# A change to a kernel

A Trainium2 kernel in raw Bass. Each change is traced through the code before it is run; then its result is given, and at the end why.

## The inputs

From the reference program:

~~~python
D_MODEL = 1024
BATCH = 1
SEQ = 256
DEPTH = 2
N_EVEN = (DEPTH + 1) // 2
N_ODD = DEPTH // 2
D_A = D_MODEL // 2
D_B = D_MODEL // 2
CONV_A = 31
CONV_B = 3
D_IN_EVEN = 2 * D_A + 3 * D_B
D_RNN = D_MODEL
RNN_BLOCK = 256
RNN_HEADS = D_RNN // RNN_BLOCK
CONV_C = 4
LRU_C = 8.0
N_EXPERTS = 16
N_EXPERT_GROUPS = 4
EXPERTS_PER_GROUP = N_EXPERTS // N_EXPERT_GROUPS
TOP_K = 2
D_EXPERT = D_MODEL
MOE_BLOCK = 128
LN_EPS = 1e-5
ALPHA = (2.0 * DEPTH) ** 0.25
BETA = (8.0 * DEPTH) ** -0.25
HEAD_DIM = 64
A_HEADS = 4
IDX_HEADS = 8
IDX_DIM = 64
DSA_TOPK_MAX = 256
DSA_IDX_SCALE = (IDX_HEADS ** -0.5) * (IDX_DIM ** -0.5)
B_HEADS = 4
MOBA_BLOCK = 256
MOBA_TOPK = 3
MOBA_Q_CHUNK = 64
C_HEADS = 8
Q_BLOCK = 128
D_FF = 2816
ROPE_THETA = 10000.0
RMS_EPS = 1e-6
A_WIDTH = A_HEADS * HEAD_DIM
B_WIDTH = B_HEADS * HEAD_DIM
C_WIDTH = C_HEADS * HEAD_DIM
MIX_WIDTH = A_WIDTH + B_WIDTH + C_WIDTH
IN_WIDTH = sum(IN_SIZES)
_drawn_inputs = setup_inputs
def setup_inputs(seed=0):
    out = dict(first_inputs(seed))
    for name, value in second_inputs(seed + 1).items():
        if name != "x":
            out[name + "_2"] = value
    return out
def setup_inputs(seed=0):
    import zlib
    import numpy as np
    out = dict(_drawn_inputs(seed))
    spreads = {}
    factors = {'even_a_ln_g': 2.682,
     'even_a_ln_b': 2.754,
     'odd_b_gate_a': 7.209,
     'odd_b_gate_x': 6.414,
     'a_q_norm_2': 6.952,
     'a_k_norm_2': 7.623,
     'b_q_norm_2': 7.714,
     'b_k_norm_2': 7.604,
     'c_q_norm_2': 6.119,
     'c_k_norm_2': 6.311}
    for name, (base, spread) in spreads.items():
        noise = np.random.default_rng([zlib.crc32(name.encode()), seed]).standard_normal(out[name].shape)
        drawn = base * np.exp(spread * noise) if base else spread * noise
        out[name] = __import__('jax').numpy.asarray(drawn.astype(out[name].dtype))
    for name, factor in factors.items():
        out[name] = (out[name] * factor).astype(out[name].dtype)
    return out
~~~

## The kernel

This version passes the check below. Parts that the changes do not touch are left out, as marked.

~~~python
from contextlib import ExitStack
import concourse.bass as bass
from concourse import mybir
ALU = mybir.AluOpType
ACT = mybir.ActivationFunctionType
AX = mybir.AxisListType.X
F32 = mybir.dt.float32
F32R = mybir.dt.float32r
I32 = mybir.dt.int32
P = 128
SEQ = 256
TB = SEQ // P
D = 1024
KC = D // P
SLOT = 2048
RAW_SLOTS = 6
SPLIT_SLOTS = 3
# ... lines 18 to 23 left out
CONV_A = 31
CONV_B = 3
EVEN_IN = 2560
CONV_C = 4
# ... lines 28 to 30 left out
EVEN_GROUPS = (0, 1, 3, 4, 2)
# ... lines 32 to 37 left out
CAP = 64
ROUNDS = SEQ // CAP
MOE_ROWS = 4
# ... lines 41 to 46 left out
MOE_OWN = 3
# ... lines 48 to 51 left out
MOE_SLOTS = MOE_XT_AT + 1
# ... lines 53 to 57 left out
HD = 64
# ... lines 59 to 62 left out
AQ, AK, AV, IQ, IK, IW, BQ, BK, BV, CQ, CK, CV, CF, CG = (
    0, 256, 320, 384, 896, 960, 968, 1224, 1480, 1736, 2248, 2760, 3272, 3280)
NORM_REGIONS = ((AQ, 5), (BQ, 8), (CQ, 16))
NORM_FIRST = (0, 5, 13)
# ... lines 67 to 78 left out
OUT_CHUNKS = KC // 2
C_EVEN_IN = 0
C_EVEN_OUT = C_EVEN_IN + 2 * (EVEN_IN // 512)
C_ODD_IN = C_EVEN_OUT + OUT_CHUNKS
# ... lines 83 to 96 left out
VEC_AT = {}
# ... lines 98 to 103 left out
class N:
    def __init__(self, base, *terms):
        self.base = base + sum(r * k for r, k in terms if isinstance(r, int))
        self.terms = tuple((r, k) for r, k in terms if not isinstance(r, int))
    def __add__(self, n):
        return N(self.base + n, *self.terms)
    def __sub__(self, n):
        return self + (-n)
    def times(self, m):
        return N(self.base * m, *[(r, k * m) for r, k in self.terms])
    def plus(self, reg, k):
        if isinstance(reg, int):
            return self + reg * k
        return N(self.base, *self.terms, (reg, k))
    @property
    def v(self):
        out = self.base
        for r, k in self.terms:
            out = r * k + out
        return out
# ... lines 124 to 129 left out
def build_program(nc, A, out):
    ctx = ExitStack()
    with ctx:
        base = (nc.sbuf_base + 63) // 64 * 64
        place = [base]
        def at(name, shape, dt=F32):
            cols = 1
            for s in shape[1:]:
                cols *= s
            t = nc.alloc_sbuf_tensor_at(name, shape, dt, offset=place[0])
            place[0] += (cols * 4 + 31) // 32 * 32
            assert place[0] <= nc.sbuf_usable_end, name
            return t
# ... lines 143 to 145 left out
        raw = [at(f"raw{i}", [P, SLOT]) for i in range(RAW_SLOTS)]
        split_base = place[0]
        w_hi = [at(f"w_hi{i}", [P, SLOT], F32R) for i in range(SPLIT_SLOTS)]
        w_lo = [at(f"w_lo{i}", [P, SLOT], F32R) for i in range(SPLIT_SLOTS)]
# ... lines 150 to 152 left out
        xT_hi, xT_lo = xT_both[:, :, 0], xT_both[:, :, 1]
        ident = at("ident", [P, P])
# ... lines 155 to 161 left out
        place[0] = spare_base
# ... lines 163 to 190 left out
        region = place[0]
# ... lines 192 to 194 left out
        region1 = place[0]
        place[0] = region1
# ... lines 197 to 199 left out
        first_xT = nc.alloc_sbuf_tensor_at("first_xT", [P, 4, SEQ], F32, offset=place[0])
        ca = at("ca", [P, 4, SEQ])
        cb = at("cb", [P, 4, SEQ])
        a2 = at("a2", [P, 4, SEQ])
        an = nc.alloc_sbuf_tensor_at("an", [P, TB, D_A], F32, offset=place[0])
        taps = at("taps", [P, 4, 2, SEQ])
        vrows = [at(f"vrows{i}", [P, P]) for i in range(len(VEC_SETS))]
# ... lines 207 to 214 stand in the diff
        xrT = at("xrT", [P, KC, CONV_C - 1 + SEQ])
        after_conv = place[0]
        place[0] = at_conv
        lru_r = at("lru_r", [P, KC, SEQ])
        place[0] = after_conv
        xc = at("xc", [P, KC, SEQ])
        whole_xT = nc.alloc_sbuf_tensor_at("whole_xT", [P, KC, SEQ], F32, offset=place[0])
        lru_i = at("lru_i", [P, KC, SEQ])
        after_odd = place[0]
        place[0] = (nc.sbuf_usable_end - 2 * SLOT * 4) // 32 * 32
# ... lines 225 to 231 stand in the diff
        hid = at("hid", [P, 512])
        xe = [xe_first, at("xe1", [P, KC, 2 * CAP])]
        heT = at("heT", [P, KC, CAP])
        pickT = at("pickT", [P, SEQ])
        gslot = at("gslot", [P, 1])
        gated = Y = hid
# ... lines 238 to 241 left out
        alpha_ident = nc.alloc_sbuf_tensor_at("alpha_ident", [P, P], F32, offset=place[0])
# ... lines 243 to 255 left out
        own = [at(f"moe_own{i}", [P, MOE_ROWS * D]) for i in range(MOE_OWN)]
# ... lines 257 to 261 left out
        place[0] = region
# ... lines 263 to 273 left out
        place[0] = region
# ... lines 275 to 277 left out
        QK = at("QK", [P, TB, 2560])
# ... lines 279 to 288 left out
        place[0] = after_qkt
# ... lines 290 to 292 left out
        place[0] = after_qkt
        place[0] = after_mix
# ... lines 295 to 301 left out
        def in_proj(name, b, col, shape, dt=F32):
# ... lines 303 to 309 left out
        acc = ctx.enter_context(nc.psum_tensor("acc", [P, 4, 512], F32))
        W = ctx.enter_context(nc.psum_tensor("W", [P, 4, 512], F32))
        landed = [sem(f"landed{i}") for i in range(RAW_SLOTS)]
        hi_ready = sem("hi_ready")
        lo_ready = sem("lo_ready")
        used = sem("used")
# ... lines 316 to 325 left out
        xt_ps, xt_hi_s, xt_lo_s = sem("xt_ps"), sem("xt_hi_s"), sem("xt_lo_s")
        tm_act = sem("tm_act")
# ... lines 328 to 333 left out
        ev = {n: sem("ev_" + n) for n in ("pad", "a", "bx", "tp", "tr", "product", "summed", "conv", "back", "mv", "std", "an", "an_ps", "silu", "done")}
        od = {n: sem("od_" + n) for n in ("pad", "tp", "tr", "xc", "gates_in", "gates", "ri", "nla", "exp", "m2", "sqrt", "done", "sp", "sp2")}
        rt = {n: sem("rt_" + n) for n in ("sums", "logits", "max", "exp", "chosen", "ranks", "ready")}
        me = {n: sem("me_" + n) for n in ("xp", "pick", "ga", "xe", "pt", "pte", "sg", "h", "tr", "hT", "y", "sc")}
# ... lines 338 to 344 left out
        mx = {n: sem("mx_" + n) for n in ("in", "sq", "ss", "std", "copied", "blank", "qkp", "qkd", "dup", "qkt", "qkta", "is", "relu",
# ... lines 346 to 349 left out
        def slot_of(c):
            return c.base % RAW_SLOTS
        def split_slot(c):
            return c.base % SPLIT_SLOTS
# ... lines 354 to 379 left out
        def turned_already(call):
            if call.base < 4:
                return 2 * call.base
            l, i = divmod(call.base - 4, 4)
            return 8 + 20 * l + (0, 4, 12, 16)[i]
# ... lines 385 to 403 left out
        def relu_of(b, i):
            n = P * (b + 1)
            at0, k = (IQ, i) if b == 0 or i < 4 else (BQ, i - 4)
            each = 512 // n
            return proj[:, k // each, at0 + n * (k % each):at0 + n * (k % each + 1)]
        def rotate(eng, src_at, dst_at, heads, scratch, between=None):
            w = heads * HD
            src = proj[:, :, src_at:src_at + w].rearrange("p b (h d) -> p b h d", d=HD)
            dst = QK[:, :, dst_at:dst_at + w].rearrange("p b (h d) -> p b h d", d=HD)
# ... lines 413 to 424 left out
        def _(sp):
            def load(c, src, shape, after_moe=None):
# ... lines 427 to 431 left out
                dst = part(raw[slot_of(c)], k * n)
                if len(dst.shape) == 2:
                    dst = dst.rearrange("p (k n) -> p k n", k=k)
# ... lines 435 to 470 left out
            def fetch_rows(layer, m, first, n):
                dst = moe_ring[m % MOE_SLOTS][:].rearrange("p (k n) -> p k n", k=MOE_ROWS)
                sp.dma_start(dst[:, first:first + n], weight_rows(layer, m)[:, first:first + n]).then_inc(moe_landed[m % MOE_SLOTS], 16)
            def fetch(layer, m):
                slot = m % MOE_SLOTS
                dst = moe_ring[slot][:].rearrange("p (k n) -> p k n", k=MOE_ROWS)
# ... lines 477 to 652 left out
            def rest(c):
                pool.wait_ge(hi_ready, c + 1)
                pool.wait_ge(lo_ready, c)
                g.tensor_tensor(w_lo[c % SPLIT_SLOTS][:], raw[c % RAW_SLOTS][:], w_hi[c % SPLIT_SLOTS][:].bitcast(F32),
                                ALU.subtract).then_inc(lo_ready, 1)
# ... lines 658 to 700 left out
        def _(act):
            s = nc.scalar
            def split(c, cols=SLOT, after_moe=None):
                if after_moe is not None:
                    act.wait_ge(moe_used, MOE_LAYER * (after_moe + 1))
                act.wait_ge(landed[slot_of(c)], landed_count(c).v)
                if c.terms or c.base >= SPLIT_SLOTS:
                    act.wait_ge(used, (c - (SPLIT_SLOTS - 1)).v)
                s.activation(part(w_hi[split_slot(c)], cols), part(raw[slot_of(c)], cols), ACT.Copy).then_inc(hi_ready, 1)
            def turned(call, gain, b):
                for q in range(4):
                    act.wait_ge(xt_ps, turned_already(call) + 4 * b + q + 1)
# ... lines 713 to 715 left out
            def scaled(call, gain):
                for q in range(4):
                    act.wait_ge(xt_ps, turned_already(call) + q + 1)
# ... lines 719 to 721 left out
            def layer_norm_router(layer):
                s.activation(std[:, 0:1], onec[:], ACT.Sqrt)
                for b in range(TB):
                    for h in range(2):
                        act.wait_ge(ln_turned, 4 * layer + 2 * b + h + 1)
                        s.activation(raw_xT[:, 4 * h:4 * h + 4, b * P:(b + 1) * P],
                                     W[:, 2 * b + h, :].rearrange("p (k t) -> p k t", k=4), ACT.Copy).then_inc(ln_copied, 1)
# ... lines 729 to 739 left out
            def upper(q, src):
                s.activation(xT_hi[:, 2 * q:2 * q + 2, :], src.rearrange("p (a t) -> p a t", a=2), ACT.Copy).then_inc(xt_hi_s, 1)
            for q in range(2):
                act.wait_ge(xt_ps, q + 1)
                s.activation(first_xT[:, 2 * q:2 * q + 2, :], W[:, q, :].rearrange("p (a t) -> p a t", a=2), ACT.Copy).then_inc(ln_copied, 1)
# ... lines 745 to 749 left out
            s.activation(w_hi[1][:, 0:SLOT // 2], raw[1][:, 0:SLOT // 2], ACT.Copy).then_inc(half_hi, 1)
            s.activation(w_hi[1][:, SLOT // 2:], raw[1][:, SLOT // 2:], ACT.Copy).then_inc(hi_ready, 1)
# ... lines 752 to 756 left out
            def columns(j):
                act.wait_ge(used, C_EVEN_IN + 2 * j + 2)
                at0 = 512 * EVEN_GROUPS[j]
                for b in range(TB):
                    last = s.activation(u_even[:, b, at0:at0 + 512], W[:, (2 * j + b) % 4, :], ACT.Sigmoid if j == 1 else ACT.Copy)
                last.then_inc(tm_act, 1)
            def channels(i):
                act.wait_ge(ev["tp"], i + 1)
                for kk in range(2):
                    c = 2 * i + kk
                    dst = (aT[:, c % 4, CONV_A - 1:], bxT[:, c % 4, CONV_B - 1:], bbT[:, c % 4, :])[c // 4]
                    last = s.activation(dst, (acc[:, i] if i < 2 else W[:, i % 4])[:, kk * SEQ:(kk + 1) * SEQ], ACT.Copy)
                last.then_inc(ev["tr"], 1)
# ... lines 770 to 817 left out
            s.activation(xT_hi[:, 0:4, :], a2[:], ACT.Copy).then_inc(ev["silu"], 1)
            split(N(C_EVEN_OUT + AHEAD))
            layer_norm_router(0)
            def softplus():
                act.wait_ge(od["sp"], 1)
                s.activation(spt[:, 1, :], spt[:, 0, :], ACT.Exp, scale=-1.0)
                act.drain()
                s.activation(spt[:, 2, :], spt[:, 1, :], ACT.Ln, bias=onec[:]).then_inc(od["sp2"], 1)
            def experts(layer):
# ... lines 827 to 836 left out
                def tokens(pair, half, bank):
                    act.wait_ge(me["ga"], NE * layer + 2 * pair + half + 1)
# ... lines 839 to 844 left out
                for e in range(NE):
# ... lines 846 to 856 left out
                    s.activation(gslot[:], W[:, 1, SEQ:SEQ + 1], ACT.Copy).then_inc(me["pte"], 1)
                    act.wait_ge(me["pte"], one)
                    act.wait_ge(moe_used, MOE_LAYER * layer + MOE_CHUNKS * (e + 1))
                    s.activation(Y[:], W[:, 2, :], ACT.Copy, scale=gslot[:]).then_inc(me["y"], 1)
                with crowded(act, layer):
                    more_rounds(layer)
            def more_rounds(layer):
                o = ov[layer]
                with act.Fori(0, ROUNDS - 1) as r:
                    with act.Fori(0, NE) as e:
                        k = N(0, (r, NE), (e, 1))
                        act.wait_ge(*ov_done(o, "gathered", k))
                        s.activation(xe[0][:, :, 0:CAP], W[:, 3, :].rearrange("p (k t) -> p k t", t=CAP), ACT.Copy).then_inc(o["scalar"], 1)
# ... lines 870 to 876 left out
                        s.activation(Y[:], W[:, 2, :], ACT.Copy, scale=gslot[:]).then_inc(o["scalar"], 1)
            def whole_copies(b):
                for h in range(2):
                    act.wait_ge(xt_ps, turned_already(N(2)) + 2 * b + h + 1)
                    s.activation(whole_xT[:, 4 * h:4 * h + 4, b * P:(b + 1) * P],
                                 acc[:, 2 * b + h, :].rearrange("p (k t) -> p k t", k=4), ACT.Copy).then_inc(ln_copied, 1)
# ... lines 883 to 886 left out
            block_root(0, 0)
            block_root(0, 1)
            whole_copies(0)
            split(N(C_ODD_IN + 2))
            whole_copies(1)
            act.drain()
# ... lines 893 to 910 stand in the diff
                s.activation(lru_i[:, (i + 4) % KC, :], acc[:, i % 4, SEQ:2 * SEQ], ACT.Sigmoid, bias=vec("odd_b_gate_x", i)).then_inc(od["ri"], 1)
            def decay(h):
                own = slice(4 * h, 4 * h + 4)
                act.wait_ge(od["nla"], h + 1)
                s.activation(lru_a[:], lru_r[:, own], ACT.Exp, scale=-1.0)
                s.activation(lru_t[:], lru_r[:, own], ACT.Tanh).then_inc(od["exp"], 1)
            def gain(h):
                act.wait_ge(od["m2"], h + 1)
# ... lines 919 to 947 stand in the diff
            gelu(3)
            split(c + 11)
            layer_norm_router(1)
            experts(1)
            root_table()
            split(N(C_LAYERS))
# ... lines 954 to 964 left out
            def row_of_roots(at0):
                act.wait_ge(rm["row"], (at0 + 1).v)
                s.activation(root_row[:], acc[:, 0, 0:SEQ], ACT.Copy).then_inc(rm["row_in"], 1)
# ... lines 968 to 999 left out
            def mixer(l, c0):
# ... lines 1001 to 1007 left out
                def positive(first, at0):
                    s.activation(proj[:, :, at0:at0 + 512], acc[:, first:first + 2, :], ACT.Relu).then_inc(mx["relu"], 1)
                def evict(j, last=False):
                    act.wait_ge(used, (c + (2 * j + 2)).v)
# ... lines 1012 to 1016 left out
                    done.then_inc(mx["copied"], 1)
                def squares_of(r):
                    at0, n = NORM_REGIONS[r]
                    act.drain()
                    s.activation(sq[:, :, 0:n * HD], proj[:, :, at0:at0 + n * HD], ACT.Square).then_inc(mx["sq"], 1)
# ... lines 1022 to 1042 left out
                s.activation(QK[:, :, 960:1024], QK[:, :, 896:960], ACT.Copy).then_inc(mx["dup"], 1)
# ... lines 1044 to 1049 left out
                act.wait_ge(mx["is"], 2 * l + 1)
                positive(0, IQ)
                split(c + 13, 4 * IN_COLS)
                act.wait_ge(mx["is"], 2 * l + 2)
# ... lines 1054 to 1082 left out
                def attention_halves(steps):
                    for i in steps:
                        q = TURN_ORDER[i]
                        act.wait_ge(xt_ps, turned_already(N(6, (l, 4))) + i + 1)
                        s.activation(xT_hi[:, 2 * q:2 * q + 2, :], attention_pair(q).rearrange("p (a t) -> p a t", a=2), ACT.Copy).then_inc(xt_hi_s, 1)
                exponentials(0)
                act.wait_ge(mx["decay"], l + 1)
                s.activation(decay_rows[:], acc[:, 0, 0:SEQ], ACT.Copy).then_inc(mx["decay_sb"], 1)
                for u in range(8):
# ... lines 1092 to 1096 left out
                    s.activation(PT[:, :, 0:n], acc[:, 0:b + 1, :].rearrange("p a (h k) -> p (a h) k", k=n),
                                 ACT.Copy).then_inc(mx["te"], 1)
# ... lines 1099 to 1134 left out
        def _(dve):
            v = nc.vector
            def rest(c, cols=SLOT):
                dve.wait_ge(hi_ready, (c + 1).v)
                v.tensor_tensor(part(w_lo[split_slot(c)], cols), part(raw[slot_of(c)], cols),
                                part(w_hi[split_slot(c)], cols).bitcast(F32), ALU.subtract).then_inc(lo_ready, 1)
# ... lines 1141 to 1213 left out
            for i, split_half in enumerate(((half_hi, 1), (hi_ready, 2))):
                own = slice(SLOT // 2 * i, SLOT // 2 * (i + 1))
# ... lines 1216 to 1239 left out
            for name, dst in (("ln1_g", router_gain), ("ln1_b", router_bias)):
                for l in range(DEPTH):
                    at0 = VEC_AT[name] + KC * l
# ... lines 1243 to 1264 left out
            v.tensor_tensor(xT_lo[:, 4:8, :], b_sums, xT_hi[:, 4:8, :].bitcast(F32), ALU.subtract).then_inc(ev["done"], 1)
# ... lines 1266 to 1287 left out
            v.tensor_tensor(xT_lo[:, 0:4, :], a2[:], xT_hi[:, 0:4, :].bitcast(F32), ALU.subtract).then_inc(ev["done"], 1)
            dve.wait_ge(lo_ready, C_EVEN_OUT + AHEAD)
            rest(N(C_EVEN_OUT + AHEAD))
            layer_norm_router(0, C_EVEN_OUT + OUT_CHUNKS)
            def top_ranks(values, both, out, n, groups):
                shape = [P, groups, n, n]
                other, own = values.unsqueeze(2).to_broadcast(shape), values.unsqueeze(3).to_broadcast(shape)
# ... lines 1295 to 1302 left out
            def softplus():
                v.scalar_tensor_tensor(spt[:, 0, :], vecs[:, VEC_AT["odd_lam"]:VEC_AT["odd_lam"] + 8], -1.0,
                                       vecs[:, VEC_AT["odd_lam"]:VEC_AT["odd_lam"] + 8], ALU.mult, ALU.max).then_inc(od["sp"], 1)
                dve.wait_ge(od["sp2"], 1)
# ... lines 1307 to 1323 left out
            def experts(layer):
# ... lines 1325 to 1376 left out
                for e in range(NE):
# ... lines 1378 to 1386 left out
                    dve.wait_ge(me["tr"], one)
# ... lines 1388 to 1419 left out
            v.memset(xrT[:, :, 0:CONV_C - 1], 0.0).then_inc(od["pad"], 1)
            dve.sem_inc(lo_ready, 1)
            dve.sem_inc(lo_ready, 1)
            rest(N(C_ODD_IN + 2))
            for q in range(4):
                dve.wait_ge(xt_hi_s, turned_already(N(2)) + q + 1)
                own = slice(2 * q, 2 * q + 2)
                v.tensor_tensor(xT_lo[:, own, :], whole_xT[:, own, :], xT_hi[:, own, :].bitcast(F32), ALU.subtract).then_inc(xt_lo_s, 1)
            def convolve(h):
                for k in range(CONV_C):
                    for c in range(4 * h, 4 * h + 4):
                        tap = vec("odd_c_dw", 8 * k + c)
                        src = xrT[:, c, k:k + SEQ]
                        if k == 0:
                            v.tensor_scalar(xc[:, c, :], src, tap, vec("odd_c_dw_b", c), ALU.mult, ALU.add)
                        else:
                            v.scalar_tensor_tensor(xc[:, c, :], src, tap, xc[:, c, :], ALU.mult, ALU.add)
                    v.drain()
                dve.sem_inc(od["xc"], 1)
            def halves_of(first, n):
# ... lines 1440 to 1445 stand in the diff
            def recurrence(h, first=(), second=()):
                own = slice(4 * h, 4 * h + 4)
                v.drain()
                dve.wait_ge(od["ri"], 4 * h + 4)
                v.tensor_tensor(lru_r[:, own], lru_r[:, own], sp8[:, own].unsqueeze(2).to_broadcast([P, 4, SEQ]), ALU.mult).then_inc(od["nla"], 1)
                turned_own = slice(4 * (1 - h), 4 * (2 - h))
                v.tensor_tensor(lru_i[:, turned_own], lru_i[:, turned_own], xc[:, own], ALU.mult)
                v.drain()
                for c in first:
                    rest(c)
                dve.wait_ge(od["exp"], h + 1)
                v.tensor_tensor(xc[:, own], lru_a[:], lru_a[:], ALU.mult)
                v.drain()
                v.scalar_tensor_tensor(lru_t[:].rearrange("p a t -> p (a t)"), xc[:, own].rearrange("p a t -> p (a t)"), 1.0,
                                       lru_t[:].rearrange("p a t -> p (a t)"), ALU.add, ALU.mult).then_inc(od["m2"], 1)
                for c in second:
                    rest(c)
                dve.wait_ge(od["sqrt"], h + 1)
                v.tensor_tensor(lru_t[:], lru_t[:], lru_i[:, turned_own], ALU.mult)
                v.drain()
                for c in range(4 * h, 4 * h + 4):
                    v.tensor_tensor_scan(lru_r[:, c, :], lru_a[:, c - 4 * h, :], lru_t[:, c - 4 * h, :], 0.0, ALU.mult, ALU.add)
# ... lines 1468 to 1485 stand in the diff
            layer_norm_router(1, C_ODD_OUT + OUT_CHUNKS)
            experts(1)
            norm_blocks(1, rm["x0"])
            dve.wait_ge(consts, 2)
            dve.wait_ge(small_in, (SMALL_LOADS + 2) * 16)
            def add_first(call, sums=acc):
                scale = half_root[:, 0:1] if sums is acc else 1.0
# ... lines 1493 to 1495 left out
            def add_second(count, sums=acc):
                scale = half_root[:, 1:2] if sums is acc else 1.0
                dve.wait_ge(used, count.v)
# ... lines 1499 to 1519 left out
            def ffn(c0, g0, last):
# ... lines 1521 to 1532 left out
                def hidden(parity, f, n):
# ... lines 1534 to 1536 left out
                    hi, lo = hT_hi[:, parity, f, :], hT_lo[:, parity, f, :]
# ... lines 1538 to 1564 left out
            def mixer(l, c0):
# ... lines 1566 to 1574 left out
                def normalise(r, between=None):
                    at0, n = NORM_REGIONS[r]
                    own = slice(NORM_FIRST[r], NORM_FIRST[r] + n)
# ... lines 1578 to 1580 left out
                    for b in range(TB):
                        heads = proj[:, b, at0:at0 + n * HD]
                        dst = heads if r < 2 else QK[:, b, 1536:2560]
# ... lines 1584 to 1620 left out
                def finish(u):
# ... lines 1622 to 1625 left out
                    for r in range(2):
                        dst = attn[:, b, 256 * grp:256 * (grp + 1)].rearrange("p (a r d) -> p r a d", r=2, d=HD)[:, r]
# ... lines 1628 to 1643 left out
                def attention_rests(steps):
                    for i in steps:
                        q = TURN_ORDER[i]
                        dve.wait_ge(xt_hi_s, turned_already(N(6, (l, 4))) + i + 1)
                        v.tensor_tensor(xT_lo[:, 2 * q:2 * q + 2, :], attention_pair(q).rearrange("p (a t) -> p a t", a=2),
                                        xT_hi[:, 2 * q:2 * q + 2, :].bitcast(F32), ALU.subtract).then_inc(xt_lo_s, 1)
                def projected(j):
                    dve.wait_ge(mx["copied"], IN_GROUPS * l + j + 1)
# ... lines 1652 to 1756 left out
        def _(pe):
# ... lines 1758 to 1771 left out
            def wait_block(call, b, kc):
                if kc % 2 == 0:
                    pe.wait_ge(xt_lo_s, turned_already(call) + 4 * b + kc // 2 + 1)
            def idle_products(n, bank, blocks=4):
                for _ in range(n):
                    t.matmul(bank[:, 0:P * blocks].rearrange("p (a k) -> p a k", a=blocks), zeros[:],
                             zeros[:].unsqueeze(1).to_broadcast([P, blocks, P]), start=True, stop=True)
# ... lines 1779 to 1782 left out
            def half_group(c0, j, half, n, turned=None, upper_rows=None):
                c = c0 + (2 * j + half)
                if upper_rows is None:
                    pe.wait_ge(lo_ready, (c + 1).v)
                else:
                    pe.wait_ge(*upper_rows)
                if turned is not None:
                    pe.wait_ge(xt_lo_s, turned)
                hi, lo = w_hi[split_slot(c)], w_lo[split_slot(c)]
                for k in range(4):
                    kc = 4 * half + k
                    if upper_rows is not None and k == 2:
                        pe.wait_ge(lo_ready, (c + 1).v)
                    for b in range(TB):
                        tok = slice(b * P, (b + 1) * P)
                        last = exact(W[:, (2 * j + b) % 4, 0:n], xT_hi[:, kc, tok], xT_lo[:, kc, tok],
                                     hi[:, SLOT // 4 * k:SLOT // 4 * k + n], lo[:, SLOT // 4 * k:SLOT // 4 * k + n], kc == 0, kc == KC - 1)
                last.then_inc(used, 1)
            def into_acc(c, kn, a_hi, a_lo, first, final, ends=None, midway=None, sums=acc):
                pe.wait_ge(lo_ready, (c + 1).v)
                hi, lo = w_hi[split_slot(c)], w_lo[split_slot(c)]
                steps = [(k, b) for b in range(TB) for k in range(kn)] if final else [(k, b) for k in range(kn) for b in range(TB)]
                for k, b in steps:
                    tok = slice(b * P, (b + 1) * P)
                    st, sp_ = first and k == 0, final and k == kn - 1
                    for n in range(2):
                        cols = slice(k * D + 512 * n, k * D + 512 * (n + 1))
                        t.matmul(sums[:, 2 * b + n, :], a_hi(k)[:, tok], hi[:, cols], start=st, stop=False)
                        t.matmul(sums[:, 2 * b + n, :], a_hi(k)[:, tok], lo[:, cols], start=False, stop=False)
                    for n in range(2):
                        cols = slice(k * D + 512 * n, k * D + 512 * (n + 1))
                        last = t.matmul(sums[:, 2 * b + n, :], a_lo(k)[:, tok], hi[:, cols], start=False, stop=sp_)
                    if ends is not None and (k, b) == (kn - 1, 0):
                        last.then_inc(ends, 1)
                    if midway is not None and (k, b) == (0, 1):
                        midway()
                last.then_inc(used, 1)
            def turn_features(q):
                for kk in range(2):
                    k = 2 * q + kk
                    for b in range(TB):
# ... lines 1824 to 1835 stand in the diff
                half_group(N(C_EVEN_IN), j, half, 512, (2, 4)[j] if j < 2 else None, (half_lo, 1) if (j, half) == (0, 1) else None)
            def turn_channels(i, bank):
                for kk in range(2):
                    c = 2 * i + kk
                    col = (0, 1536, 1024)[c // 4] + (c % 4) * P
                    for b in range(TB):
                        last = t.transpose(bank[:, kk * SEQ + b * P:kk * SEQ + (b + 1) * P], u_even[:, b, col:col + P], ident[:])
                last.then_inc(ev["tp"], 1)
            def whole_chunk():
                pe.wait_ge(landed[0], 16)
                pe.wait_ge(ln_copied, 2)
                for kc in range(4):
# ... lines 1848 to 1851 left out
                    for b in range(TB):
                        last = t.matmul(W[:, b, :], first_xT[:, kc, b * P:(b + 1) * P], raw[0][:, 512 * kc:512 * (kc + 1)], start=(kc == 0), stop=False)
                last.then_inc(used, 1)
# ... lines 1855 to 1876 left out
            pe.wait_ge(tm_act, 5)
# ... lines 1878 to 1888 left out
            pe.wait_ge(ev["tr"], 6)
# ... lines 1890 to 1925 left out
            def scatter(done, first=False, ends=None):
                for b in range(TB):
                    for n in range(2):
                        half = slice(CAP * n, CAP * (n + 1))
# ... lines 1930 to 1947 left out
            def turn_hidden():
                for k in range(4):
                    last = t.transpose(W[:, 0, k * P:(k + 1) * P], every_fourth(hid, k), ident[:])
                return last
            def experts(layer):
                i = layer
                for b in range(TB):
                    pe.wait_ge(ln_raw, 2 * layer + b + 1)
                    for kc in range(KC):
                        last = t.transpose(raw_turned(b, kc), x[:, b, kc * P:(kc + 1) * P], ident[:])
                        if kc % 4 == 3:
                            last.then_inc(ln_turned, 1)
                for b in range(TB):
                    for kc in range(KC):
                        if kc % 4 == 0:
                            pe.wait_ge(ln_copied, 2 + 8 * layer + 2 * b + kc // 4 + 1)
# ... lines 1964 to 1970 stand in the diff
                t.matmul(W[:, 1, NE:2 * NE], ones, top2[:, 0, :], start=True, stop=False)
# ... lines 1972 to 1978 stand in the diff
                gather_pair(0, 1, 2)
                def chunk(m, bank, stationary, q):
                    if m == MOE_AHEAD:
                        pe.wait_ge(ahead_in, 96 * (layer + 1))
                        upper, lower = picks[1][:].rearrange("p a b t -> p (a b t)"), ahead_half[:]
                        row_halves(bank, stationary, MOE_ROWS * q, ahead_row[:, 0:512], ahead_row[:, 512:])
                        second = xe[1][:].rearrange("p k t -> p (k t)")
                        row_halves(bank, stationary, MOE_ROWS * q + 1, second[:, 0:512], second[:, 512:])
                        row_halves(bank, stationary, MOE_ROWS * q + 2, lower, upper)
                        return halves(bank, stationary, MOE_ROWS * q + 3, moe_ring[m % MOE_SLOTS], 3 * D).then_inc(moe_used, 1)
                    if m == MOE_EARLY:
                        pe.wait_ge(moe_landed[m % MOE_SLOTS], moe_count(layer, m))
                        pe.wait_ge(early_in, 48 * (layer + 1))
                        for k in range(MOE_ROWS - 1):
                            halves(bank, stationary, MOE_ROWS * q + k, moe_ring[m % MOE_SLOTS], k * D)
                        return row_halves(bank, stationary, MOE_ROWS * q + 3, hid[:], heT[:].rearrange("p k t -> p (k t)")).then_inc(moe_used, 1)
# ... lines 1995 to 2012 left out
                for e in range(NE):
# ... lines 2014 to 2036 left out
                    turn_hidden().then_inc(me["tr"], 1)
# ... lines 2038 to 2047 left out
            def more_rounds(layer):
                o = ov[layer]
                pe.sem_inc(o["free"], 1)
                with pe.Fori(0, ROUNDS - 1) as r:
                    with pe.Fori(0, NE) as e:
                        k = N(0, (r, NE), (e, 1))
                        def row(i, bank, stationary, kc):
                            pe.wait_ge(o["landed"], (k.times(24) + (i + 1)).times(16).v)
                            halves(bank, stationary, kc, ov_raw, 0).then_inc(o["free"], 1)
# ... lines 2057 to 2071 left out
            c = N(C_ODD_IN)
            def turn_whole(b, ready):
                pe.wait_ge(*ready)
                for kc in range(KC):
                    last = t.transpose(acc[:, 2 * b + kc // 4, P * (kc % 4):P * (kc % 4 + 1)], x[:, b, kc * P:(kc + 1) * P], ident[:])
                    if kc % 4 == 3:
                        last.then_inc(xt_ps, 1)
            def whole_half(half, b):
                pe.wait_ge(landed[slot_of(c + half)], landed_count(c + half).v)
# ... lines 2081 to 2100 stand in the diff
                    i = 2 * h + jc
                    if i >= 4:
                        pe.wait_ge(od["ri"], i - 3)
                    for part in range(2):
                        for ic in range(2):
                            cols = slice((2 * h + ic) * 256 + jc * P, (2 * h + ic) * 256 + (jc + 1) * P)
                            last = t.matmul(acc[:, i % 4, part * SEQ:(part + 1) * SEQ], gate_w[part][:, cols], xc[:, 2 * h + ic, :],
                                            start=(ic == 0), stop=(ic == 1))
                    last.then_inc(od["gates"], 1)
            turn_whole(0, (ln_x0, 1))
            whole_half(0, 0)
            turn_whole(1, (x_ready, 3))
# ... lines 2113 to 2142 stand in the diff
            experts(1)
            def ffn(c0, h0, call, norm_count, midway=None):
                def first_gates(c):
                    hi, lo = w_hi[split_slot(c)], w_lo[split_slot(c)]
                    def cols(kc, f):
                        return slice(kc * FF_COLS + f * P, kc * FF_COLS + (f + 1) * P)
                    def wide(kc, f):
                        return t.matmul(W[:, 2 * f, :], hi[:, cols(kc, f)], xT_both[:, kc].rearrange("p h t -> p (h t)"),
# ... lines 2151 to 2156 left out
                    pe.wait_ge(lo_ready, (c + 1).v)
                    for f in range(2):
                        for kc in range(KC):
                            t.matmul(W[:, 2 * f, 0:SEQ], lo[:, cols(kc, f)], xT_hi[:, kc, :], start=False, stop=False)
                        wide(KC - 1, f).then_inc(used if f else ff["first"], 1)
                def columns(c, f, bank, first=False):
                    hi, lo = w_hi[split_slot(c)], w_lo[split_slot(c)]
                    for kc in range(KC):
                        if first:
                            wait_block(call, 0, kc)
                        cols = slice(kc * FF_COLS + f * P, kc * FF_COLS + (f + 1) * P)
                        wide, narrow = W[:, bank, :], W[:, bank, 0:SEQ]
                        if kc < KC - 1:
                            t.matmul(wide, hi[:, cols], xT_both[:, kc].rearrange("p h t -> p (h t)"), start=(kc == 0), stop=False)
                            t.matmul(narrow, lo[:, cols], xT_hi[:, kc, :], start=False, stop=False)
                        else:
                            t.matmul(narrow, lo[:, cols], xT_hi[:, kc, :], start=False, stop=False)
                            last = t.matmul(wide, hi[:, cols], xT_both[:, kc].rearrange("p h t -> p (h t)"), start=False, stop=True)
                    return last
                def up(c, n, first=False):
# ... lines 2177 to 2180 left out
                    for f, i in order:
# ... lines 2182 to 2185 left out
                        if f == 0:
                            pe.wait_ge(lo_ready, (c + (i + 1)).v)
                        columns(c + i, f, 2 * f + i, first and f == 0 and i == 0).then_inc(used if f else ff["first"], 1)
# ... lines 2189 to 2216 left out
            def mixer(l, c0):
# ... lines 2218 to 2220 left out
                def first_half(half, b):
                    pe.wait_ge(lo_ready, (c + half + 1).v)
                    hi, lo = w_hi[split_slot(c + half)], w_lo[split_slot(c + half)]
# ... lines 2224 to 2230 left out
                def columns(j, half):
                    if j >= 2 and half == 0:
                        pe.wait_ge(mx["copied"], IN_GROUPS * l + j - 1)
                    half_group(c, j, half, IN_COLS)
# ... lines 2235 to 2243 left out
                def index_products(b):
# ... lines 2245 to 2250 left out
                    last.then_inc(mx["is"], 1)
# ... lines 2252 to 2254 left out
                first_half(0, 1).then_inc(used, 1)
                first_half(1, 1).then_inc(used, 1)
# ... lines 2257 to 2297 left out
                def scores(u):
# ... lines 2299 to 2306 left out
                    for h in (0, 1, 2, 3):
                        k, o = 2 * (u % 2) + h % 2, (h // 2) * n
                        hh = 4 * (grp - 2) + h
                        q, kk = ((h // 2, 2), (8 + h // 2, 10 + h // 2), (12 + hh // 2, 16 + hh // 2), (12 + hh // 2, 16 + hh // 2))[grp]
                        t.matmul(W[:, k, o:o + n], rows(q, h % 2, slice(b * P, (b + 1) * P)), rows(kk, h % 2, slice(0, n)),
                                 start=(h < 2), stop=False, skip_group_check=True)
                        if grp >= 2:
                            half = slice(HD * (h % 2), HD * (h % 2 + 1))
                            t.matmul(W[:, k, o:o + n], head_rows[half, hh // 2, :], decay_rows[half, 0:n], start=False, stop=False,
                                     skip_group_check=True)
# ... lines 2317 to 2331 left out
                for u in range(8):
# ... lines 2333 to 2357 left out
                    for i in range(4):
                        h = 2 * (i % 2) + i // 2
                        hh = 4 * (grp - 2) + h
                        col = (AV, BV + HD * h, CV + HD * hh, CV + HD * hh)[grp]
# ... lines 2362 to 2396 left out
~~~

## The check

Each version is built for the chip and then run in the instruction-level simulator with its race detector on. The run must end, and the outputs must be finite and agree with the reference within bounds. A version can fail by a data race, a semaphore race, a deadlock, NaN or inf, wrong values, a read of memory that it has not written, or a refusal by the build. The simulator fills memory that was never written with NaN and refuses most reads of bytes that still belong to an earlier tile.

## Change 1, to the kernel above

~~~diff
--- before.py
+++ after.py
@@ -207,8 +207,6 @@
         router_bias = at("router_bias", [P, KC, DEPTH, NE])
         u_even = at("u_even", [P, TB, EVEN_IN])
         place[0] = region1
-        u_rec = at("u_rec", [P, 2, TB, 512])
-        place[0] = region1
         lru_a = at("lru_a", [P, 4, SEQ])
         lru_t = at("lru_t", [P, 4, SEQ])
         at_conv = place[0]
@@ -225,7 +223,6 @@
         gate_w = [at(f"gate_w{i}", [P, SLOT]) for i in range(2)]
         place[0] = region
         yT = nc.alloc_sbuf_tensor_at("yT", [P, KC, SEQ], F32, offset=region)
-        u_gate = at("u_gate", [P, 2, TB, 512])
         place[0] = region1
         xe_first = at("xe0", [P, KC, 2 * CAP])
         picks_first = at("picks0", [P, 2, TB, P])
@@ -893,18 +890,12 @@
             for q in range(4):
                 s.activation(xT_hi[:, 2 * q:2 * q + 2, :], whole_xT[:, 2 * q:2 * q + 2, :], ACT.Copy).then_inc(xt_hi_s, 1)
             act.wait_ge(od["pad"], 1)
-            def columns(j):
-                act.wait_ge(used, C_ODD_IN + 2 * j + 2)
-                for b in range(TB):
-                    dst = (u_rec, u_gate)[j // 2][:, j % 2, b, :]
-                    last = s.activation(dst, W[:, (2 * j + b) % 4, :], ACT.Copy)
-                last.then_inc(tm_act, 1)
             def recurrent(i):
-                act.wait_ge(od["tp"], i + 1)
-                s.activation(xrT[:, 2 * i:2 * i + 2, CONV_C - 1:], acc[:, i, :].rearrange("p (a t) -> p a t", a=2), ACT.Copy).then_inc(od["tr"], 1)
+                act.wait_ge(used, C_ODD_IN + 2 * (i // 2) + 2)
+                s.activation(xrT[:, 2 * i:2 * i + 2, CONV_C - 1:], W[:, i, :].rearrange("p (a t) -> p a t", a=2), ACT.Copy).then_inc(od["tr"], 1)
             def gelu(i):
-                act.wait_ge(od["tp"], 4 + 2 * (i // 2 + 1))
-                s.activation(yT[:, 2 * i:2 * i + 2, :], W[:, i % 2, :].rearrange("p (a t) -> p a t", a=2), ACT.Gelu_apprx_tanh).then_inc(od["tr"], 1)
+                act.wait_ge(used, C_ODD_IN + 4 + 2 * (i // 2) + 2)
+                s.activation(yT[:, 2 * i:2 * i + 2, :], W[:, i, :].rearrange("p (a t) -> p a t", a=2), ACT.Gelu_apprx_tanh).then_inc(od["tr"], 1)
             def gates(i):
                 act.wait_ge(od["gates"], i + 1)
                 s.activation(lru_r[:, i, :], acc[:, i % 4, 0:SEQ], ACT.Sigmoid, bias=vec("odd_b_gate_a", i))
@@ -919,29 +910,25 @@
                 s.activation(lru_t[:], lru_t[:], ACT.Sqrt).then_inc(od["sqrt"], 1)
             c = N(C_ODD_IN)
             split(c + 3)
-            columns(0)
+            recurrent(0)
+            recurrent(1)
             split(c + 4)
             split(c + 5)
-            recurrent(0)
-            recurrent(1)
-            columns(1)
+            recurrent(2)
+            recurrent(3)
             split(c + 6)
             split(c + 7)
-            recurrent(2)
-            recurrent(3)
-            columns(2)
-            split(c + 8)
             for i in range(4):
                 gates(i)
             decay(0)
+            split(c + 8)
             gain(0)
             gelu(0)
             gelu(1)
+            split(c + 9)
             for i in range(4, 8):
                 gates(i)
-            split(c + 9)
             decay(1)
-            columns(3)
             split(c + 10)
             gain(1)
             gelu(2)
@@ -1440,6 +1427,7 @@
                 own = slice(first, first + n)
                 v.tensor_tensor(xc[:, own], lru_r[:, own], yT[:, own], ALU.mult)
                 v.drain()
+                dve.wait_ge(used, C_ODD_IN + 6 + (first // 4 + 1))
                 v.tensor_copy(xT_hi[:, own], xc[:, own])
                 v.drain()
                 v.tensor_tensor(xT_lo[:, own], xc[:, own], xT_hi[:, own].bitcast(F32), ALU.subtract).then_inc(od["done"], 1)
@@ -1468,18 +1456,19 @@
                 v.drain()
                 dve.wait_ge(od["tr"], 6 + 2 * h)
             c = N(C_ODD_IN)
-            for k in range(3, 6):
-                rest(c + k)
+            rest(c + 3)
             dve.wait_ge(od["tr"], 2)
             convolve(0)
-            rest(c + 6)
+            rest(c + 4)
+            rest(c + 5)
             dve.wait_ge(od["tr"], 4)
             convolve(1)
+            rest(c + 6)
             rest(c + 7)
-            rest(c + 8)
-            recurrence(0)
+            recurrence(0, (), (c + 8,))
             halves_of(0, 4)
-            recurrence(1, (c + 9,), (c + 10,))
+            rest(c + 9)
+            recurrence(1, (), (c + 10,))
             halves_of(4, 2)
             halves_of(6, 2)
             rest(c + 11)
@@ -1824,12 +1813,12 @@
                         last = t.transpose(W[:, q, kk * SEQ + b * P:kk * SEQ + (b + 1) * P], x[:, b, k * P:(k + 1) * P], ident[:])
                 last.then_inc(xt_ps, 1)
             pe.wait_ge(ev["pad"], 1)
-            idle_products(6, W[:, 3, :])
+            idle_products(12, W[:, 3, :], 2)
             pe.wait_ge(ident_ok, 1)
             pe.wait_ge(x_in, 16)
             for q in range(2):
                 turn_features(q)
-            idle_products(4, W[:, 3, :])
+            idle_products(8, W[:, 3, :], 2)
             def even_columns(j, half):
                 if j >= 2 and half == 0:
                     pe.wait_ge(tm_act, j - 1)
@@ -1964,7 +1953,7 @@
                         last = t.matmul(acc[:, 0, NE * b:NE * (b + 1)], raw_xT[:, kc, b * P:(b + 1) * P], router_gain[:, kc, layer, :],
                                         start=(kc == 0), stop=(kc == KC - 1))
                 last.then_inc(rt["logits"], 1)
-                idle_products(12, W[:, 0, :])
+                idle_products(24, W[:, 0, :], 2)
                 pe.wait_ge(rt["chosen"], i + 1)
                 ones = tri[:, P:2 * P]
                 t.matmul(W[:, 1, 0:NE], tri_strict[:], top2[:, 0, :], start=True, stop=True)
@@ -1972,7 +1961,7 @@
                 t.matmul(W[:, 1, NE:2 * NE], tri_strict[:], top2[:, 1, :], start=False, stop=True).then_inc(rt["ranks"], 1)
                 t.matmul(acc[:, 1, 0:NE], ones, top2[:, 0, :], start=True, stop=False)
                 t.matmul(acc[:, 1, 0:NE], ones, top2[:, 1, :], start=False, stop=True).then_inc(rt["ranks"], 1)
-                idle_products(6, W[:, 0, :])
+                idle_products(12, W[:, 0, :], 2)
                 pe.wait_ge(me["pick"], NE * layer + 2)
                 pe.wait_ge(me["xp"], layer + 1)
                 gather_pair(0, 0, 3)
@@ -2081,20 +2070,29 @@
                 pe.wait_ge(ln_copied, 6 + 2 * b + half + 1)
                 for k in range(4):
                     kc = 4 * half + k
-                    last = t.matmul(W[:, b, :], whole_xT[:, kc, b * P:(b + 1) * P], raw[slot_of(c + half)][:, 512 * k:512 * (k + 1)],
-                                    start=(kc == 0), stop=(kc == KC - 1))
+                    for i in range(4):
+                        at0 = SEQ * (i % 2) + P * b
+                        last = t.matmul(W[:, i // 2, at0:at0 + P], raw[slot_of(c + half)][:, 512 * k + P * i:512 * k + P * (i + 1)],
+                                        whole_xT[:, kc, b * P:(b + 1) * P], start=(kc == 0 and b == 0 and i % 2 == 0), stop=(kc == KC - 1),
+                                        skip_group_check=True)
                 return last
-            def odd_columns(j, half, copied=None):
-                if copied is not None:
-                    pe.wait_ge(tm_act, EVEN_IN // 512 + copied)
-                half_group(c, j, half, 512, turned_already(N(2)) + 4 if j == 1 else None)
-            def turn_columns(i, src, bank):
-                pe.wait_ge(tm_act, EVEN_IN // 512 + i // 2 + 1)
-                for kk in range(2):
-                    col = (2 * i + kk) % KC * P
-                    for b in range(TB):
-                        last = t.transpose(bank[:, kk * SEQ + b * P:kk * SEQ + (b + 1) * P], src[:, col // 512, b, col % 512:col % 512 + P], ident[:])
-                last.then_inc(od["tp"], 1)
+            def odd_channels(j, half):
+                n = c + (2 * j + half)
+                if j >= 2 and half == 0:
+                    pe.wait_ge(od["tr"], 2 * (j - 1))
+                pe.wait_ge(lo_ready, (n + 1).v)
+                if j == 1:
+                    pe.wait_ge(xt_lo_s, turned_already(N(2)) + 4)
+                hi, lo = w_hi[split_slot(n)], w_lo[split_slot(n)]
+                for k in range(4):
+                    kc = 4 * half + k
+                    for i in range(4):
+                        out = W[:, (2 * j + i // 2) % 4, SEQ * (i % 2):SEQ * (i % 2 + 1)]
+                        own = slice(512 * k + P * i, 512 * k + P * (i + 1))
+                        t.matmul(out, hi[:, own], xT_hi[:, kc, :], start=(kc == 0 and i % 2 == 0), stop=False, skip_group_check=True)
+                        t.matmul(out, hi[:, own], xT_lo[:, kc, :], start=False, stop=False, skip_group_check=True)
+                        last = t.matmul(out, lo[:, own], xT_hi[:, kc, :], start=False, stop=(kc == KC - 1), skip_group_check=True)
+                last.then_inc(used, 1)
             def gate_products(h):
                 pe.wait_ge(od["xc"], h // 2 + 1)
                 for jc in range(2):
@@ -2113,30 +2111,19 @@
             whole_half(1, 0)
             whole_half(0, 1).then_inc(used, 1)
             whole_half(1, 1).then_inc(used, 1)
-            odd_columns(1, 0)
-            turn_columns(0, u_rec, acc[:, 0])
-            turn_columns(1, u_rec, acc[:, 1])
-            odd_columns(1, 1)
-            odd_columns(2, 0, 1)
-            turn_columns(2, u_rec, acc[:, 2])
-            turn_columns(3, u_rec, acc[:, 3])
-            odd_columns(2, 1)
+            odd_channels(1, 0)
+            odd_channels(1, 1)
+            odd_channels(2, 0)
             pe.wait_ge(od["gates_in"], 32)
-            pe.wait_ge(od["tr"], 4)
             gate_products(0)
             gate_products(1)
-            odd_columns(3, 0, 2)
-            turn_columns(4, u_gate, W[:, 0])
-            turn_columns(5, u_gate, W[:, 1])
+            odd_channels(2, 1)
+            odd_channels(3, 0)
             gate_products(2)
             gate_products(3)
-            odd_columns(3, 1)
+            odd_channels(3, 1)
             pe.wait_ge(od["ri"], 8)
             for i, ready in enumerate((1, 1, 2, 3)):
-                if i == 1:
-                    pe.wait_ge(od["tr"], 6)
-                    turn_columns(6, u_gate, W[:, 0])
-                    turn_columns(7, u_gate, W[:, 1])
                 pe.wait_ge(od["done"], ready)
                 into_acc(N(C_ODD_OUT + i), 2, lambda k: xT_hi[:, 2 * i + k, :], lambda k: xT_lo[:, 2 * i + k, :], i == 0, i == OUT_CHUNKS - 1,
                          ln_acc0 if i == OUT_CHUNKS - 1 else None)
~~~

### Trace

1. Hunks in order:
 - Allocation: `u_rec` (at `region1`) and `u_gate` (at `region`) go.
 - ACT: `columns` goes with its `tm_act` increments. `recurrent` and `gelu` read `W` banks and wait on `used`. Splits 4 to 9 are reordered.
 - DVE `halves_of`: a new wait on `used` before `xT_hi` is written.
 - DVE main order: rests 4, 5, 6, 8 and 9 are moved.
 - Idle products: twice as many, half as wide, in `W[:, 3]` and `W[:, 0]`.
 - `whole_half`: channel-major output in banks 0 and 1 of `W`.
 - `odd_channels` replaces `odd_columns` and `turn_columns`, which drops `od["tp"]`.
 - PE main order: the `od["tr"]` waits go.

2. Does removing the tiles move any address? `u_rec` is followed by `place[0] = region1`. `yT` is placed with `offset=region` without advancing `place`, so `u_gate` lay over `yT`, and `place[0] = region1` follows. No later address moves. All printed writers and readers of both names are removed.

3. `whole_half` operands: stationary `raw[...][:, 512k+128i : +128]` has features on partitions and 128 channels. Moving `whole_xT[:, kc, b*P:(b+1)*P]` has the same features and 128 tokens. Both are F32. The output is channels by tokens in bank `i // 2` at column `256*(i%2) + 128*b`. So W0 holds channels 0 and 1 and W1 holds 2 and 3, each with 256 tokens. That is the `(a t)` view `recurrent(0)` and `recurrent(1)` read into `xrT[:, 0:2]` and `xrT[:, 2:4]`.

4. Are the start flags right with four regions per bank? At b=0, kc=0, i=0 starts bank 0 and clears its bits; i=1 has no start and meets clear bits at columns 256..383, so it overwrites. i=2 and i=3 do the same in bank 1. kc=1..7 accumulate. At b=1, kc=0, no start: columns 128..255 and 384..511 were cleared and not written since, so they overwrite. The Trainium skill's PSUM page describes this idiom: one `first_mm` per bank and quadrant, later groups in disjoint columns. `turn_whole(1)` between them writes only `acc`.

5. `whole_half(0, 0)` now writes W1 before `(x_ready, 3)`. Could a reader of W1 remain? The printed W1 reader in layer 0 is the `gslot` copy, which precedes `me["y"]`. `turn_whole(0, (ln_x0, 1))` comes after the experts and a norm of `x`. `whole_half` also waits `ln_copied`, 7 for its first call. The middle of the norm is left out; no printed line there reads W1. Nothing printed opposes the write.

6. `odd_channels(j, half)` for j=1: chunk c+2 or c+3, output bank `(2 + i//2) % 4`, so 2 and 3; j=2 gives 0 and 1; j=3 gives 2 and 3. `hi[:, own]` takes 128 columns of the 512-wide block k, as `half_group` laid them out. The moving `xT_hi[:, kc, :]` is 256 tokens, F32R as the stationary is. Three products are kept. Start is on the first product of kc=0 for even i; odd i overwrites cleared columns; half 1 has kc=4..7, no start. The (2,0) and (2,1) halves are separated only by gate products in `acc`.

7. `used` relative to `C_ODD_IN`: the two whole increments give 2, then (1,0)=3, (1,1)=4, (2,0)=5, (2,1)=6, (3,0)=7, (3,1)=8. `recurrent(0,1)` wait 2 and `recurrent(2,3)` wait 4: banks 0..3 in turn. `gelu(0,1)` wait 6 and read W0, W1; `gelu(2,3)` wait 8 and read W2, W3. Gate channels 0..3 come from j=2 and 4..7 from j=3, matching `yT[:, 2*i:2*i+2]`.

8. Reuse of banks: (2,0) waits `od["tr"]` 2, after the reads of W0 and W1. (3,0) waits 4, after those of W2 and W3. While ACT reads banks 0 and 1 at `gelu(0)`, PE writes banks 2 and 3 or `acc`. No bank is shared by two engines. `od["tr"]` totals 8 as DVE's `6 + 2 * h` needs.

9. Gate products lost `od["tr"]` 4. The earlier `acc` contents are the `turn_whole` transposes, read by `whole_copies`; `whole_half` waits `ln_copied` 7, 8, 9 and 10, covering all four banks. For i>=4, `od["ri"]` i-3 remains, and `od["ri"]` 8 stands before `into_acc`.

10. `xT_hi` is still read by (3,0) at kc 0..3 and (3,1) at kc 4..7 while DVE reaches `halves_of`. `halves_of(0, 4)` waits 6+1=7, so (3,0) is done. `halves_of(4, 2)` waits 6+2=8 and `halves_of(6, 2)` also 8. The later `xT_lo` write is covered too. All these increments come from PE, whose matmuls complete in order.

11. `lru_r` overlays `xrT`. `gates(0..3)` write bytes 0..4095 of it. `xrT` channel 4 starts at 4*259*4=4144, so `convolve(1)` is untouched; channels 0..3 were consumed before `od["xc"]` 1, which the gate products waited for. `lru_i` overlays `whole_xT`: DVE's reads precede `convolve(0)`, and PE's precede the gates. `lru_a` takes its first write in `decay(0)`, after `od["nla"]` 1. `gates(4..7)` need `od["xc"]` 2.

12. Could the new split order hang? Split n needs `used` n-2. Split 5 needs 3, from (1,0) with chunk 2. Split 6 needs 4: (1,1) needs rest 3, first on DVE. Split 7 needs 5: (2,0) needs rest 4, after `convolve(0)`, which needs only `tr` 2. Gates 0..3 need `convolve(0)` and `od["gates_in"]`. Rest 6 and rest 7 come after `convolve(1)` (`tr` 4) and need splits 6 and 7, both before the gates.

13. `decay(0)` needs `nla` 1, after `ri` 4. Split 8 needs 6: (2,1) needs rest 5, done. DVE's rest 8 lies after `m2`, and split 8 comes before `gain(0)`, so `sqrt` 1 is reachable. `gelu(0,1)` need 6, giving `tr` 6. `halves_of(0, 4)` needs 7. Split 9 needs 7; rest 9 follows. `gates(4..7)` need PE's i=4..7 with `ri` 1..4. `decay(1)`, split 10 (needs 8), `gain(1)` with `m2` 2, `gelu(2,3)` with 8, `tr` 8: no cycle. Split 11 needs 9, the first `into_acc`, which needs rest 8 and `done` 1. It closes.

14. `w_lo` reuse: rest n waits `hi_ready` n+1, and that split waited `used` n-2, so the slot's last reader is finished.

15. Idle products: `bank[:, 0:256]` as two blocks matches the `[P, 2, P]` broadcast. No printed line reads the zeros in columns 256..511; the printed later uses of W0 are transposes or start their own sums.

16. Removed increments: `tm_act` now stops at 5 and `od["tp"]` at 0. The printed waits on `tm_act` are the even ones (`j - 1` and 5), and none on `od["tp"]` remains. SP and pool waits, including the one for the gate weight load, are partly left out.

17. No fault is found. The riskiest access is DVE's overwrite of `xT_hi` under PE's last projection, closed by `dve.wait_ge(used, C_ODD_IN + 6 + (first // 4 + 1))`. Second is the shared start per bank, closed by disjoint columns. The forecast is a pass; an unseen wait on a dropped semaphore is the remaining risk.

Verdict before the run: it passes the check (chance of passing: 87 in 100).

### Result

The version passed the check. It also gave the right result on a Trainium2 chip.

## Why change 1 passed

A near version failed with a data race:

~~~text
RaceCondition: Single-core race (core 0)
WRITE(xT_both_62) without proper synchronization with prior op READ(xT_both_62) which is PE instruction #1902, but this WRITE is only synchronized with PE instructions through #1890.
Prior Instruction I-8563 :  PE Matmult out=[dt.float32@W_set+1792:[[2048, 128], [1, 256]]] in=[dt.float32r@xT_both_62_set:[[4096, 128], [1, 256]], dt.float32r@w_lo2_60_set+384:[[2048, 128], [1, 128]]] start_tensor_calc=False stop_tensor_calc=False tile_size=(128, 128) tile_position=(0, 0) 
Current Instruction I-4119 : DVE TensorCopy out=[dt.float32r@xT_both_62_set:[[4096, 128], [512, 4], [1, 256]]] in=[dt.float32@xc_117_set:[[2048, 128], [1, 1024]]] 
~~~

From that version to this one:

~~~diff
--- before.py
+++ after.py
@@ -1428,4 +1428,5 @@
                 v.tensor_tensor(xc[:, own], lru_r[:, own], yT[:, own], ALU.mult)
                 v.drain()
+                dve.wait_ge(used, C_ODD_IN + 6 + (first // 4 + 1))
                 v.tensor_copy(xT_hi[:, own], xc[:, own])
                 v.drain()
@@ -1813,10 +1814,10 @@
                 last.then_inc(xt_ps, 1)
             pe.wait_ge(ev["pad"], 1)
-            idle_products(6, W[:, 3, :])
+            idle_products(12, W[:, 3, :], 2)
             pe.wait_ge(ident_ok, 1)
             pe.wait_ge(x_in, 16)
             for q in range(2):
                 turn_features(q)
-            idle_products(4, W[:, 3, :])
+            idle_products(8, W[:, 3, :], 2)
             def even_columns(j, half):
                 if j >= 2 and half == 0:
@@ -1953,5 +1954,5 @@
                                         start=(kc == 0), stop=(kc == KC - 1))
                 last.then_inc(rt["logits"], 1)
-                idle_products(12, W[:, 0, :])
+                idle_products(24, W[:, 0, :], 2)
                 pe.wait_ge(rt["chosen"], i + 1)
                 ones = tri[:, P:2 * P]
@@ -1961,5 +1962,5 @@
                 t.matmul(acc[:, 1, 0:NE], ones, top2[:, 0, :], start=True, stop=False)
                 t.matmul(acc[:, 1, 0:NE], ones, top2[:, 1, :], start=False, stop=True).then_inc(rt["ranks"], 1)
-                idle_products(6, W[:, 0, :])
+                idle_products(12, W[:, 0, :], 2)
                 pe.wait_ge(me["pick"], NE * layer + 2)
                 pe.wait_ge(me["xp"], layer + 1)
~~~

The easiest place to break was DVE's reuse of `xT_hi`. PE still reads chunks 0 to 3 in `odd_channels(3, 0)` and 4 to 7 in `odd_channels(3, 1)`, while `halves_of` overwrites them. The added `dve.wait_ge(used, C_ODD_IN + 6 + (first // 4 + 1))` asks for +7 before chunks 0 to 3 and +8 before the rest. Those are the increments of the two halves.

The near version lacks that wait, and its message fits exactly. The write covers four chunks, so it is `halves_of(0, 4)`. The read has output `W+1792` (bank 3, column 256) and weights `w_lo2+384`. That is the `lo` product of (3,0) with `k == 0` and `i == 3`, its twelfth matmul. 1890 + 12 = 1902, so #1890 is likely the last matmul of (2,1), `used` +6. That is all that the `gelu(0)` and `gelu(1)` waits carried to DVE through `od["tr"]` 6.

The rule comes from the code and the message: a write must be ordered after the last reader on another engine, here by a wait for an increment on that reading matmul or on a later matmul. The Trainium skill's TensorE page adds that matmuls complete in program order. The channel-major sums rest on one start per bank with disjoint columns, which its PSUM page supports.

The trace in hindsight. The forecast was right. Step 10 decided it: it names the overwrite of `xT_hi` under (3,0) and (3,1) and finds the counts 7, 8 and 8, the very order whose absence raced in the near version. No step that the verdict rests on proves false. Step 5 is too narrow where it calls the `gslot` copy the printed reader of W1 in layer 0: `layer_norm_router(0)` also reads bank 1 through `W[:, 2 * b + h, :]`. That read is harmless, because PE waits for `ln_copied` up to 6 before the router products finish, long before `whole_half`. Steps 5 and 16 rested partly on left-out lines, for other readers of `W` bank 1 and for unseen waits on `tm_act` or `od["tp"]`. The simulator pass settles both for the checker, and the right result on the chip agrees. Steps 12 and 13 traced the new split, rest and gate order to a full close, which the finished run bears out.

To carry over. When removing a copy stage lets projections on PE run later beside the DVE work, recheck each operand buffer that DVE reuses. Its wait must reach the increment of the last matmul half reading those chunks, not one carried over from an earlier half.
